# A change to a kernel

A Trainium2 kernel in raw Bass. Each change is traced through the code before it is run; then its result is given, and at the end why.

## The inputs

From the reference program:

~~~python
D_MODEL = 2048
BATCH = 1
SEQ = 512
DEPTH = 1
CHUNK = 64
N_BRANCH = 4
BRANCH_W = D_MODEL // 4
GMLP_BLOCK = 128
GMLP_GROUPS = 4
GMLP_GW = BRANCH_W // GMLP_GROUPS
HEAD_DIM = 64
N_Q_HEADS = BRANCH_W // HEAD_DIM
N_KV_HEADS = 2
Q_PER_KV = N_Q_HEADS // N_KV_HEADS
WINDOW = 128
WIN_CHUNKS = WINDOW // CHUNK
POOL_WINDOWS = (2, 4, 8, 16)
POOL_GROUPS = 4
POOL_GW = BRANCH_W // POOL_GROUPS
POOL_OUT_GW = D_MODEL // POOL_GROUPS
CONV_W = 31
D_FF = -(-8 * D_MODEL // (3 * 256)) * 256
IN_A = 2 * BRANCH_W
IN_B_Q = N_Q_HEADS * HEAD_DIM
IN_B_KV = N_KV_HEADS * HEAD_DIM
IN_B = IN_B_Q + 2 * IN_B_KV
IN_C = BRANCH_W
IN_D = 2 * BRANCH_W
D_IN = IN_A + IN_B + IN_C + IN_D
NEG = float(np.finfo(np.float32).min)
kernel_name = "hybrid_gated_parallel_mixers_chunk_causal"
_drawn_inputs = setup_inputs
def setup_inputs(seed: int = 0) -> dict:
    key = jax.random.key(seed)
    ks = jax.random.split(key, 32)
    L, D = DEPTH, D_MODEL
    def nrm(k, shape, scale):
        return jax.random.normal(k, shape, jnp.float32) * scale
    def gain(k, shape):
        return 1.0 + nrm(k, shape, 0.05)
    return {
        "x": nrm(ks[0], (BATCH, SEQ, D), 1.0),
        "norm_mix_pre": gain(ks[1], (L, D)),
        "norm_mix_post": gain(ks[2], (L, D)),
        "norm_ffn_pre": gain(ks[3], (L, D)),
        "norm_ffn_post": gain(ks[4], (L, D)),
        "w_in": nrm(ks[5], (L, D, D_IN), D ** -0.5),
        "a_vnorm_g": gain(ks[6], (L, BRANCH_W)),
        "a_vnorm_b": nrm(ks[7], (L, BRANCH_W), 0.02),
        "a_w_s": nrm(ks[8], (L, GMLP_GROUPS, GMLP_BLOCK, GMLP_BLOCK), GMLP_BLOCK ** -0.5),
        "a_b_s": gain(ks[9], (L, GMLP_GROUPS, GMLP_BLOCK)),
        "a_w_out": nrm(ks[10], (L, BRANCH_W, D), BRANCH_W ** -0.5),
        "b_sinks": nrm(ks[11], (L, N_Q_HEADS), 0.5),
        "b_w_out": nrm(ks[12], (L, BRANCH_W, D), BRANCH_W ** -0.5),
        "c_w_map": nrm(ks[13], (L, POOL_GROUPS, POOL_GW, POOL_OUT_GW), POOL_GW ** -0.5),
        "c_scale": gain(ks[14], (L, D)),
        "d_w_dw": nrm(ks[15], (L, CONV_W, BRANCH_W), CONV_W ** -0.5),
        "d_b_dw": nrm(ks[16], (L, BRANCH_W), 0.02),
        "d_ln_g": gain(ks[17], (L, BRANCH_W)),
        "d_ln_b": nrm(ks[18], (L, BRANCH_W), 0.02),
        "d_w_out": nrm(ks[19], (L, BRANCH_W, D), BRANCH_W ** -0.5),
        "w_gate": nrm(ks[20], (L, N_BRANCH, D, D), D ** -0.5),
        "b_gate": nrm(ks[21], (L, N_BRANCH, D), 0.02),
        "w_o": nrm(ks[22], (L, D, D), D ** -0.5),
        "w_ffn_in": nrm(ks[23], (L, D, 2 * D_FF), D ** -0.5),
        "w_ffn_out": nrm(ks[24], (L, D_FF, D), D_FF ** -0.5),
    }
def setup_inputs(seed=0):
    import zlib
    import numpy as np
    out = dict(_drawn_inputs(seed))
    spreads = {}
    factors = {'a_vnorm_g': 3.343,
     'a_vnorm_b': 8.0,
     'a_b_s': 3.03,
     'b_sinks': 8.0,
     'd_b_dw': 3.766,
     'd_ln_g': 2.732,
     'd_ln_b': 8.0,
     'b_gate': 8.0}
    for name, (base, spread) in spreads.items():
        noise = np.random.default_rng([zlib.crc32(name.encode()), seed]).standard_normal(out[name].shape)
        drawn = base * np.exp(spread * noise) if base else spread * noise
        out[name] = __import__('jax').numpy.asarray(drawn.astype(out[name].dtype))
    for name, factor in factors.items():
        out[name] = (out[name] * factor).astype(out[name].dtype)
    return out
~~~

## The kernel

This version passes the check below. Parts that the changes do not touch are left out, as marked.

~~~python
from contextlib import ExitStack
import numpy as np
import concourse.bass as bass
from concourse import mybir
F32 = mybir.dt.float32
F16 = mybir.dt.float16
I32 = mybir.dt.int32
ALU = mybir.AluOpType
ACT = mybir.ActivationFunctionType
AX = mybir.AxisListType
P = 128
D = 2048
S = 512
HS = S // 2
KT = D // P
KP = KT // 2
# ... lines 17 to 19 left out
DFF = 5632
FT = DFF // P
# ... lines 22 to 36 left out
WSCALE = 256.0
UNSCALE = 1.0 / WSCALE
UW = KP * P
STAGES, RING = 8, 4
SU = 7
N_IN = 13
PAIRS = KT // 2
C_D, C_B, C_AV, C_AU, C_C = 0, 4, 7, 9, 11
BRANCHES = (3, 1, 0, 2)
PLAIN_O, PLAIN_FFN = 2, 4
PIECES = (8, 7, 7)
PIECE_AT = (0, 8, 15)
NX = len(PIECES) * PAIRS
# ... lines 50 to 55 left out
U_F = O_UNIT[PAIRS - 1] + SU
U_FS = U_F + 4 * (PLAIN_FFN - 1)
U_X = U_FS + SU * (FT - PLAIN_FFN)
U_END = U_X + SU * NX
Q_X = 4 * N_IN + 20 * PAIRS + 4 * PAIRS + 4 * FT
CS_G, CS_O = 0, 4 * (PAIRS - 1)
CS_F = CS_O + PAIRS - PLAIN_O
CS_X = CS_F + FT - PLAIN_FFN
E_G, E_O = N_IN, N_IN + 4
E_F = E_O + PAIRS
UNIT_AT, UNIT_W, UNIT_SUMS, FREED = [], [], [], []
def plain_units(widths):
    for w in widths:
        FREED.append(len(UNIT_AT) + 1)
        UNIT_AT.append(len(FREED) - 1)
        UNIT_W.append(w)
        UNIT_SUMS.append(0)
def strassen_units(cs, width=UW, order=range(7)):
    u, q = len(UNIT_AT), len(FREED)
    UNIT_AT.extend([(q, q + 2, q + 2, q, q + 1, q + 3, q + 3)[i] for i in order])
# ... lines 76 to 81 stand in the diff
    plain_units((UW,) * 4 + ((2 * P,) if b == 2 else (UW,)))
for jj in range(1, PAIRS):
    for j, b in enumerate(BRANCHES):
        strassen_units(CS_G + 4 * (jj - 1) + j)
        plain_units((2 * P,) if b == 2 else (UW,))
for _ in range(PLAIN_O):
    plain_units((UW,) * 4)
for c in range(PLAIN_O, PAIRS):
    if c >= PAIRS - 4:
        plain_units((UW,))
    assert len(UNIT_AT) == O_UNIT[c]
    strassen_units(CS_O + c - PLAIN_O)
assert len(UNIT_AT) == U_F
# ... lines 95 to 105 stand in the diff
for q in range(len(FREED)):
    slot = q % STAGES if q < Q_X else X_SLOTS[(q - Q_X) % 5]
    had = [r for r in range(max(0, q - 2 * STAGES), q) if SLOT[r] == slot]
    SLOT.append(slot)
    PREV.append(had[-1] if had else None)
    LANDS.append(16 + (LANDS[had[-1]] if had else 0))
DONE = [None] * U_END
FIRST_FFN = [(E_UNIT + [U_F + i for i in range(4)])[n] for n in (0, 4, 1, 5, 2, 3, 6, 7)]
for n, u in enumerate([u for u in range(U_F) if u not in E_UNIT] + FIRST_FFN + list(range(U_F + 4, U_END))):
    DONE[u] = n + 1
RING_UNITS = [u for u in range(U_END) if u not in E_UNIT]
# ... lines 117 to 132 left out
    def up(self):
        self.n += 1
        return self.n
    def now(self):
        return self.n
def at(base, per_turn=0, turn=None):
    return base if turn is None else turn * per_turn + base
def block_program(nc, x, w_in, w_gate, w_branch, w_c, w_o, w_ffn_in, w_ffn_out, vecs_d, rows_d, ws_d,
                  out, x2_spill, t_spill, y_spill):
    with ExitStack() as ctx:
        def sb(name, shape, dt):
            return ctx.enter_context(nc.sbuf_tensor(name, shape, dt))
        def sem(name):
            return ctx.enter_context(nc.semaphore(name))
        K2 = KT * S
        b2 = BT * S
        stage = sb("stage", [P, STAGES, UW], F32)
        wq = sb("wq", [P, RING, 2, UW], F16)
        region_t = sb("region_t", [P, K2], F32)
        region_f = sb("region_f", [P, K2 + K2 + K2 // 2 + K2], F32)
        work = sb("work", [P, 2304], F32)
        vecs = sb("vecs", [P, NV], F32)
        ident = sb("ident", [P, P], F32)
# ... lines 156 to 162 stand in the diff
        lnstat = sb("lnstat", [P, NB, 6], F32)
        lnmv = sb("lnmv", [P, NB, 2], F32)
        lnrs = sb("lnrs", [P, NB], F32)
        smax = sb("smax", [P, 2, 8], F32)
        poolfix = sb("poolfix", [P, 4, 16], F32)
        posi = sb("posi", [P, 16], I32)
        warm = sb("warm", [P, 1], F32)
# ... lines 170 to 174 left out
        H, O, E, X = 0, K2, 2 * K2, 2 * K2 + K2 // 2
# ... lines 176 to 179 left out
        t_ffn = view(region_f, H + 12 * S, 4 * S, F32, "p (u q s) -> p u q s", u=2, q=4)
# ... lines 181 to 206 left out
        h2 = merged
# ... lines 208 to 217 left out
        tset = view(region_t, 0, K2, F16, "p (q i l s) -> p q i l s", q=4, i=KP, l=2)
# ... lines 219 to 222 left out
        cb = view(work, 3 * HS, 2 * S, F32, "p (t s) -> p t s", t=2)
# ... lines 224 to 240 left out
        Q1, Q2, Q3, Q4 = 4, 5, 2, 3
        Y_BANK = 6
        x_landed = [sem(f"x_landed{i}") for i in range(PAIRS)]
        vecs_landed, rows_landed, ws_landed = sem("vecs_landed"), sem("rows_landed"), sem("ws_landed")
        landed = [sem(f"landed{i}") for i in range(STAGES)]
        res_landed = [sem(f"res_landed{i}") for i in range(2)]
        x2_spilled, x2_landed = sem("x2_spilled"), [sem(f"x2_landed{i}") for i in range(4)]
        out_stored = sem("out_stored")
        t_spilled, y_spilled, y_landed = sem("t_spilled"), sem("y_spilled"), [sem(f"y_landed{i}") for i in range(2)]
        t_back = [[sem(f"t_back{p}_{q}") for q in range(4)] for p in range(3)]
        consts_ready, ident_zero, ident_ready, posi_ready = (
# ... lines 252 to 257 stand in the diff
        x_squared, sq_ready, sq_used = sem("x_squared"), sem("sq_ready"), sem("sq_used")
        sum_ready, rms_ready, rinv_ready = sem("sum_ready"), sem("rms_ready"), sem("rinv_ready")
        irms_ready, rinv_copied = sem("irms_ready"), sem("rinv_copied")
        h_hi, h_lo, rinv_scaled = sem("h_hi"), sem("h_lo"), sem("rinv_scaled")
        gate_open, qk_hi, gelu_ready, gate_scaled = sem("gate_open"), sem("qk_hi"), sem("gelu_ready"), sem("gate_scaled")
        mix_scaled = sem("mix_scaled")
        glu_ready = sem("glu_ready")
        conv_added, csq_added = sem("conv_added"), sem("csq_added")
        conv_done, mean_done, centered, csq_ready, var_done, cstd_ready, cnorm_ready, silu_ready, d_hi, d_lo = (
            sem(n) for n in ("conv_done", "mean_done", "centered", "csq_ready", "var_done",
                             "cstd_ready", "cnorm_ready", "silu_ready", "d_hi", "d_lo"))
        vt_done, vt_ready, s_done, s_used, s_shift, exp_ready, prob_ready, pt_done, pt_ready = (
            sem(n) for n in ("vt_done", "vt_ready", "s_done", "s_used", "s_shift", "exp_ready",
                             "prob_ready", "pt_done", "pt_ready"))
        pv_done, b_hi, b_lo = sem("pv_done"), sem("b_hi"), sem("b_lo")
        qk_lo, vt_lo, pt_lo = sem("qk_lo"), sem("vt_lo"), sem("pt_lo")
        av_done, av_used, lnvar_ready, lnstd_ready, vn_ready, sv_done, au_ready, a_hi, a_lo = (
            sem(n) for n in ("av_done", "av_used", "lnvar_ready", "lnstd_ready", "vn_ready",
                             "sv_done", "au_ready", "a_hi", "a_lo"))
        win_ready, win_used, c_hi, c_lo = (
            sem(n) for n in ("win_ready", "win_used", "c_hi", "c_lo"))
        y_used, merged_ready, m_hi, m_lo = (
            sem(n) for n in ("y_used", "merged_ready", "m_hi", "m_lo"))
        osq_ready, osq_used, osum_ready = sem("osq_ready"), sem("osq_used"), sem("osum_ready")
        tail_sq, y_dve = sem("tail_sq"), sem("y_dve")
        x2_ready, x2sq_used, f_gate, f_silu, f_ready, f_hi, f_lo, y_scaled, y_pool, y_sum, y_act = (
            sem(n) for n in ("x2_ready", "x2sq_used", "f_gate", "f_silu", "f_ready", "f_hi", "f_lo",
                             "y_scaled", "y_pool", "y_sum", "y_act"))
        fs_made, fs_hi, fs_lo, fscale_ready, mean2_ready = (
            sem(n) for n in ("fs_made", "fs_hi", "fs_lo", "fscale_ready", "mean2_ready"))
        p1_kept, y_made, y_kept = sem("p1_kept"), sem("y_made"), sem("y_kept")
        act_step, dve_step, pool_step = sem("act_step"), sem("dve_step"), sem("pool_step")
# ... lines 290 to 298 left out
        def _(sp):
            def load(q, src, width=UW):
                if PREV[q] is not None:
                    sp.wait_ge(lo_ready, FREED[PREV[q]])
                sp.dma_start(stage[:, SLOT[q], 0:width], src).then_inc(landed[SLOT[q]], 16)
# ... lines 304 to 347 left out
            def load_x(n, j):
                w = PIECES[n % 3] * P
# ... lines 350 to 357 left out
            last = U_X - SU
            for j in range(4):
                load_x(0, j)
            sp.wait_ge(t_spilled, 16 * PIECE_AT[2])
# ... lines 362 to 373 stand in the diff
            bring_sums(1, 1)
            sp.wait_ge(unit_done, DONE[last + 5])
            bring_sums(1, 2)
            load_x(1, 1)
            sp.wait_ge(unit_done, DONE[last + 6])
# ... lines 379 to 391 left out
            def bring_x2(r, u):
                sp.wait_ge(x2_spilled, 128)
                sp.wait_ge(unit_done, DONE[u])
                some = slice(8 * (r % 2), 8 * (r % 2) + 8)
                sp.dma_start(x2b[:, r // 2, some, :], x2_spill[:, r // 2, some, :]).then_inc(x2_landed[r], 16)
            for n in range(3, NX):
                u = U_X + SU * (n - 1)
                for j in range(4):
                    load_x(n, j)
                    if n % 3 == 1 and j == 2:
                        c = n // 3 - 1
                        sp.wait_ge(y_kept, 2 * c + 2)
                        sp.dma_start(y_spill[:, 2 * c:2 * c + 2, :], cb).then_inc(y_spilled, 16)
# ... lines 405 to 410 left out
            sp.wait_ge(unit_done, DONE[U_END - 2 * SU - 1])
            sp.wait_ge(y_spilled, 16 * (PAIRS - 1))
            sp.dma_start(ffn[:, 0:12, :], y_spill[:, 0:12, :]).then_inc(y_landed[0], 16)
            sp.wait_ge(unit_done, DONE[U_END - SU - 1])
# ... lines 415 to 435 left out
        def _(pool):
# ... lines 437 to 455 left out
            for i in range(BT):
                pool.wait_ge(gate_open, i + 1)
                nc.gpsimd.tensor_tensor(glu[:, i, :], squares[:, 2 * (i % 2), :], squares[:, 2 * (i % 2) + 1, :],
                                        ALU.mult).then_inc(glu_ready, 1)
            pool.wait_ge(evicted1, C_C + 2)
            for g in range(BT):
# ... lines 462 to 464 left out
                for k in range(g + 1):
# ... lines 466 to 468 left out
                    step.up()
                    last = nc.gpsimd.tensor_tensor(dst[:, d:S], src[:, d:S], src[:, 0:S - d], ALU.add)
                    last.then_inc(pool_step, 1)
                    pool.wait_ge(pool_step, step.up())
# ... lines 473 to 478 stand in the diff
                    nc.gpsimd.memset(std[:, :], 0.0).then_inc(pool_step, 1)
                    pool.wait_ge(pool_step, step.up())
                    for b in range(PAIRS):
                        pool.wait_ge(sq_ready, b + 1)
                        nc.gpsimd.tensor_tensor(std[:, :], std[:, :], squares[:, 2 * (b % 2), :], ALU.add).then_inc(pool_step, 1)
# ... lines 484 to 489 stand in the diff
                    pool.wait_ge(sum_ready, 2)
                nc.gpsimd.memset(std[:, :], 0.0).then_inc(pool_step, 1)
                pool.wait_ge(pool_step, step.up())
                for p in range(PAIRS):
                    for t in range(2):
# ... lines 495 to 498 left out
                        nc.gpsimd.tensor_tensor(std[:, :], std[:, :], src, ALU.add).then_inc(osq_used, 1)
# ... lines 500 to 502 left out
            for i, first, n, half in POOL_ADDS:
                pool.wait_ge(y_scaled, i + 1)
                some = x2_part(first, n, half)
                nc.gpsimd.tensor_tensor(some, some, part(ffn, first, n, half), ALU.add).then_inc(y_pool, 1)
        @block.scalar
# ... lines 508 to 515 stand in the diff
                    dst = wq_e[:, E_UNIT.index(u), 0, 0:UNIT_W[u]]
                elif 4 <= u < 8:
                    dst = wq_t[:, u - 4, 0, 0:UNIT_W[u]]
                else:
                    dst = wq[:, WSLOT[u], 0, 0:UNIT_W[u]]
                    if u >= RING:
                        act.wait_ge(unit_done, DONE[WPREV[u]])
                nc.scalar.activation(dst, stage[:, SLOT[q], 0:UNIT_W[u]], ACT.Copy, scale=WSCALE).then_inc(hi_ready, 1)
            def hi_chunk(n):
                for q in range(4 * n, 4 * n + 4):
                    act.wait_ge(landed[q % STAGES], 16 * (q // STAGES + 1))
                act.wait_ge(unit_done, DONE[4 * (n - 2) + 3])
                dst = (wq_t if n % 2 else wq)[:, :, 0, :]
                nc.scalar.activation(dst, stage[:, 4 * (n % 2):4 * (n % 2) + 4, :], ACT.Copy, scale=WSCALE).then_inc(hi_ready, 4)
            def mean_root(src, n, eps, done, value, ready):
                act.wait_ge(done, value)
                nc.scalar.activation(std[:, :], src, ACT.Sqrt, scale=1.0 / n, bias=eps).then_inc(ready, 1)
            def norm_root(i, src, done, value, eps=RMS_EPS):
                act.wait_ge(done, value)
# ... lines 535 to 686 left out
            def keep_product(u, cs, i):
                act.wait_ge(unit_done, DONE[u])
                if cs >= 1:
                    act.wait_ge(c_read, 3 * (cs - 1) + (3, 3, 2)[i])
                nc.scalar.activation(copies[:, i, :], psum[:, Q1, 0:HS], ACT.Copy).then_inc(copied, 1)
# ... lines 692 to 802 left out
            def t_high_ffn(i):
                act.wait_ge(t_made, 2 * KP + i + 1)
                nc.scalar.activation(tset[:, :, i, 0, :], t_ffn[:, i % 2, :, :], ACT.Copy).then_inc(t_hi, 1)
            def silu(j):
                act.wait_ge(f_gate, j + 1)
                nc.scalar.activation(cb[:, 0, :], cb[:, 0, :], ACT.Silu, scale=UNSCALE).then_inc(f_silu, 1)
# ... lines 809 to 848 left out
                hi(u + 8 + i)
            def ffn_chunk(c):
                u, cs = U_FS + SU * (c - PLAIN_FFN), CS_F + c - PLAIN_FFN
                keep_product(u, cs, 1)
# ... lines 853 to 860 stand in the diff
                    f_high(c // 2 - 1)
                hi(u + 7)
                keep_product(u + 4, cs, 2)
                hi(u + 8)
                hi(u + 9)
                hi(u + 10)
            for c in range(PLAIN_FFN, FT):
                ffn_chunk(c)
            def keep_p1(c):
                act.wait_ge(unit_done, DONE[U_X + SU * (3 * c + 2) + 4])
# ... lines 871 to 873 left out
            def y_tile(c, t):
# ... lines 875 to 877 left out
                nc.scalar.activation(o_square, cb[:, t, :], ACT.Square, scale=UNSCALE).then_inc(osq_ready, 1)
# ... lines 879 to 941 left out
        def _(dve):
            step, adds = Count(), Count()
            V = nc.vector
            def lo(u):
# ... lines 946 to 953 left out
                V.scalar_tensor_tensor(out=slot[:, 1, 0:w], in0=stage[:, SLOT[q], 0:w], scalar=WSCALE,
                                       in1=slot[:, 0, 0:w], op0=ALU.mult, op1=ALU.subtract).then_inc(lo_ready, 1)
            def lo_chunk(n):
                slots = wq_t if n % 2 else wq
                dve.wait_ge(hi_ready, 4 * n + 4)
                V.scalar_tensor_tensor(out=slots[:, :, 1, :], in0=stage[:, 4 * (n % 2):4 * (n % 2) + 4, :], scalar=WSCALE,
                                       in1=slots[:, :, 0, :], op0=ALU.mult, op1=ALU.subtract).then_inc(lo_ready, 4)
            def quarters(u):
                return [stage[:, SLOT[UNIT_AT[u] + i], 0:UNIT_W[u]] for i in range(4)]
            def make_s3(u, cs):
                a, c, d, b = quarters(u)
                for q in (UNIT_AT[u], UNIT_AT[u] + 1):
                    dve.wait_ge(landed[SLOT[q]], LANDS[q])
                V.tensor_tensor(c, a, c, ALU.subtract).then_inc(sums_made, 1)
            def make_s2(u, cs):
                a, c, d, b = quarters(u)
                dve.wait_ge(lo_ready, u + 2)
                dve.wait_ge(sums_made, 4 * cs + 1)
                V.tensor_tensor(d, d, c, ALU.subtract).then_inc(sums_made, 1)
            def make_s1(u, cs):
                a, c, d, b = quarters(u)
                dve.wait_ge(sums_made, 4 * cs + 2)
                V.tensor_tensor(a, a, d, ALU.add).then_inc(sums_made, 1)
            def make_s4(u, cs):
                a, c, d, b = quarters(u)
                dve.wait_ge(lo_ready, u + 6)
                V.tensor_tensor(b, b, d, ALU.subtract).then_inc(sums_made, 1)
            def c22_c21(u, cs):
                dve.wait_ge(unit_done, DONE[u + 3])
                dve.wait_ge(copied, 3 * cs + 3)
                V.tensor_tensor(cb[:, 1, 0:HS], psum[:, Q3, 0:HS], copies[:, 2, :], ALU.add).then_inc(c_read, 1)
                V.tensor_tensor(cb[:, 1, HS:S], psum[:, Q2, 0:HS], copies[:, 2, :], ALU.add).then_inc(c_read, 1)
            def c12_c11(u, cs):
# ... lines 987 to 992 stand in the diff
                V.tensor_tensor(t[:, 0, :], t[:, 1, :], t[:, 0, :], ALU.subtract).then_inc(dve_step, 1)
                dve.wait_ge(dve_step, step.up())
                V.tensor_tensor(t[:, 1, :], t[:, 1, :], t[:, 2, :], ALU.subtract).then_inc(dve_step, 1)
                dve.wait_ge(dve_step, step.up())
                V.tensor_tensor(t[:, 3, :], t[:, 3, :], t[:, 1, :], ALU.subtract).then_inc(t_made, 1)
            def t_low(i, t, done):
                dve.wait_ge(t_hi, done)
                V.tensor_tensor(tset[:, :, i, 1, :], t, tset[:, :, i, 0, :], ALU.subtract).then_inc(t_lo, 1)
# ... lines 1001 to 1007 left out
            for v0, v1 in ((V_POST, V_FPRE), (V_FPOST, V_BG)):
                V.tensor_scalar(vecs[:, v0:v1], vecs[:, v0:v1], UNSCALE, None, ALU.mult).then_inc(cs_ready, 1)
# ... lines 1010 to 1022 left out
            def x_low(b):
                for k in (2 * b, 2 * b + 1):
                    dve.wait_ge(h_hi, k + 1)
                    hk = tile_set(h, k)
                    V.scalar_tensor_tensor(out=hk[:, :, 1, :], in0=x_in[:, k, :].rearrange("p (h s) -> p h s", h=2),
                                           scalar=vecs[:, V_PRE + k:V_PRE + k + 1], in1=hk[:, :, 0, :],
                                           op0=ALU.mult, op1=ALU.subtract).then_inc(h_lo, 1)
            def add_squares(b):
# ... lines 1031 to 1033 left out
                V.tensor_tensor(x_squares[:, 0, :, :], x_squares[:, 0, :, :], x_squares[:, SQ_SLOT[b], :, :],
                                ALU.add).then_inc(sq_used, 1)
# ... lines 1036 to 1353 left out
            def gate(jj, j):
                u, cs = U_G + GU * (jj - 1) + (SU + 1) * j, CS_G + 4 * (jj - 1) + j
                following = (u + SU + 1, cs + 1) if cs + 1 < CS_O else None
# ... lines 1357 to 1411 left out
            def o_chunk(c):
                u, cs = O_UNIT[c], CS_O + c - PLAIN_O
                v = O_UNIT[c + 1] if c + 1 < PAIRS else U_F
                following = (v, cs + 1) if c + 1 < PAIRS else None
# ... lines 1416 to 1444 left out
            def add_x(k, n):
                dve.wait_ge(mix_scaled, k + n)
                V.tensor_tensor(res[:, k:k + n, :], res[:, k:k + n, :], mix[:, k:k + n, :], ALU.add).then_inc(x2_ready, n)
# ... lines 1448 to 1450 left out
            def h2_low(k):
# ... lines 1452 to 1454 left out
                V.scalar_tensor_tensor(out=hk[:, :, 1, :], in0=res[:, k, :].rearrange("p (h s) -> p h s", h=2),
                                       scalar=vecs[:, V_FPRE + k:V_FPRE + k + 1], in1=hk[:, :, 0, :],
                                       op0=ALU.mult, op1=ALU.subtract).then_inc(h_lo, 1)
# ... lines 1458 to 1476 left out
            def evict_ffn(c):
# ... lines 1478 to 1481 left out
                dve.wait_ge(unit_done, DONE[last - 2 if c >= 2 else last])
                V.tensor_tensor(cb[:, 0, :], psum[:, bank, :], rinv_sb[:, :], ALU.mult).then_inc(f_gate, 1)
            def f_product(c):
                if c < PLAIN_FFN:
                    dve.wait_ge(unit_done, DONE[U_F + 4 * c - 1 if c else E_UNIT[3]])
                    up = psum[:, FFN_BANK[c] + 1, :]
                else:
                    dve.wait_ge(c_read, 3 * (CS_F + c - PLAIN_FFN) + 2)
                    up = cb[:, 1, :]
                dve.wait_ge(f_silu, c + 1)
                if c >= 4:
# ... lines 1493 to 1499 stand in the diff
                dve.wait_ge(f_ready, 2 * i + 2)
                dve.wait_ge(f_hi, i + 1)
                V.tensor_tensor(f[:, i, :, 1, :], t[:, 2:5, :], f[:, i, :, 0, :], ALU.subtract).then_inc(f_lo, 1)
            def f_sum(i):
                f_sum_321(i)
                f_sum_4(i)
            def f_sum_321(i):
                t = f_pair[i % 2]
                dve.wait_ge(f_lo, i + 1)
                V.tensor_tensor(t[:, 2, :], t[:, 1, :], t[:, 2, :], ALU.subtract).then_inc(dve_step, 1)
                dve.wait_ge(dve_step, step.up())
                V.tensor_tensor(t[:, 0:2, :], t[:, 3, :].unsqueeze(1).to_broadcast([P, 2, HS]), t[:, 1:3, :],
                                ALU.subtract).then_inc(fs_made, 1)
            def f_sum_4(i):
                t = f_pair[i % 2]
                dve.wait_ge(fs_made, 2 * i + 1)
                V.tensor_tensor(t[:, 3, :], t[:, 4, :], t[:, 1, :], ALU.subtract).then_inc(fs_made, 1)
            def f_sums_low(i):
                dve.wait_ge(fs_hi, i + 1)
# ... lines 1519 to 1525 stand in the diff
            lo(u)
            lo(u + 1)
            x_sums(0)
# ... lines 1529 to 1534 left out
            inverse_root(3, beside_root)
            V.tensor_copy(rinv_sb[:, :], rinv).then_inc(rinv_copied, 1)
            V.tensor_reduce(fscale[:, 0:1], psum[:, 7, NB:2 * NB], AX.X, ALU.add).then_inc(dve_step, 1)
            dve.wait_ge(dve_step, step.up())
# ... lines 1539 to 1550 stand in the diff
            x_sums(3)
            lo(u + 3)
            x_low(3)
            evict_ffn(1)
# ... lines 1555 to 1565 left out
            f_sums_low(0)
            x_low(6)
            evict_ffn(2)
            x_sums(7)
# ... lines 1570 to 1594 stand in the diff
                if c % 2:
                    f_sums_low(c // 2 - 1)
# ... lines 1597 to 1604 stand in the diff
                c12_c11(u, cs)
                dve.wait_ge(c_read, 3 * cs + 3)
                V.tensor_tensor(cb[:, 0, :], cb[:, 0, :], rinv_sb[:, :], ALU.mult).then_inc(f_gate, 1)
                lo(u + 10)
            for c in range(PLAIN_FFN, FT):
                ffn_chunk(c)
            def y_sums(c, part):
                b = 4 * (c % 2)
                if part == 0:
                    dve.wait_ge(unit_done, DONE[U_X + SU * (3 * c + 2) + 4])
                    dve.wait_ge(p1_kept, c + 1)
                    V.tensor_tensor(copies[:, 0, :], psum[:, b, HS:S], copies[:, 1, :], ALU.add).then_inc(dve_step, 1)
                    dve.wait_ge(dve_step, step.up())
                    V.tensor_tensor(copies[:, 2, :], psum[:, b + 2, 0:HS], copies[:, 0, :], ALU.add).then_inc(dve_step, 1)
                    V.tensor_tensor(copies[:, 0, :], psum[:, b + 1, 0:HS], copies[:, 0, :], ALU.add).then_inc(dve_step, 1)
# ... lines 1620 to 1623 left out
                    V.tensor_tensor(cb[:, 1, :].rearrange("p (h s) -> p h s", h=2),
                                    psum[:, b + 1, :].rearrange("p (h s) -> p h s", h=2),
                                    copies[:, 2, :].unsqueeze(1).to_broadcast([P, 2, HS]), ALU.add).then_inc(y_made, 1)
                else:
                    dve.wait_ge(unit_done, DONE[U_X + SU * (3 * c + 2) + 6])
                    V.tensor_tensor(cb[:, 0, :].rearrange("p (h s) -> p h s", h=2),
# ... lines 1630 to 1636 stand in the diff
                make_s4(u, cs)
                if n == 0:
                    f_product(FT - 1)
                if following:
                    make_s3(*following)
# ... lines 1642 to 1645 left out
                if following:
# ... lines 1647 to 1651 left out
                if following:
                    lo(u + 8)
                    make_s2(*following)
                    make_s1(*following)
                    lo(u + 9)
                if n % 3 == 2:
                    y_sums(n // 3, 1)
# ... lines 1659 to 1665 stand in the diff
                lo(u + 6)
                dve.wait_ge(unit_done, DONE[u + 2])
                dve.wait_ge(p1_kept, c + 1)
                V.tensor_tensor(copies[:, 0, :], psum[:, b, HS:S], copies[:, 1, :], ALU.add).then_inc(dve_step, 1)
                dve.wait_ge(unit_done, DONE[u + 3])
                dve.wait_ge(dve_step, step.up())
                V.tensor_tensor(copies[:, 2, :], psum[:, b + 2, 0:HS], copies[:, 0, :], ALU.add).then_inc(dve_step, 1)
                dve.wait_ge(dve_step, step.up())
                dve.wait_ge(y_spilled, 16 * c)
                V.tensor_tensor(cb[:, 1, HS:S], psum[:, b + 1, HS:S], copies[:, 2, :], ALU.add).then_inc(y_made, 1)
                dve.wait_ge(unit_done, DONE[u + 4])
                V.tensor_tensor(cb[:, 0, HS:S], psum[:, b + 3, HS:S], copies[:, 1, :], ALU.add).then_inc(y_made, 1)
                dve.wait_ge(unit_done, DONE[u + 5])
                V.tensor_tensor(cb[:, 1, 0:HS], psum[:, b + 1, 0:HS], copies[:, 2, :], ALU.add).then_inc(y_made, 1)
                V.tensor_tensor(copies[:, 0, :], psum[:, b + 1, 0:HS], copies[:, 0, :], ALU.add).then_inc(dve_step, 1)
                last_root(1)
                dve.wait_ge(dve_step, step.up())
                dve.wait_ge(unit_done, DONE[u + 6])
                V.tensor_tensor(cb[:, 0, 0:HS], psum[:, b + 3, 0:HS], copies[:, 0, :], ALU.add).then_inc(y_made, 1)
# ... lines 1685 to 1688 left out
            def scale_y(i):
# ... lines 1690 to 1699 left out
                V.tensor_tensor(part(ffn, first, 4, half), part(ffn, first, 4, half),
                                r.unsqueeze(1).to_broadcast([P, 4, HS]), ALU.mult).then_inc(y_scaled, 1)
            def add_x2(i):
# ... lines 1703 to 1705 left out
                V.tensor_tensor(x2_part(first, n, half), x2_part(first, n, half), part(ffn, first, n, half),
                                ALU.add).then_inc(y_dve, 1)
# ... lines 1708 to 1718 left out
        def _(pe):
# ... lines 1720 to 1918 left out
            def product(u, bank, x, start):
                for i in range(KP):
                    last = three_half(bank, wq[:, WSLOT[u]], i * P, x(i), start and i == 0, i == KP - 1)
                last.then_inc(unit_done, 1)
            def strassen(s, u, cs, first=False, units=0, chunks=0, turn=None):
                pe.wait_ge(lo_ready, at(u + 1, units, turn))
                if not first:
                    pe.wait_ge(copied, at(3 * cs, 3 * chunks, turn))
                product(u, Q1, lambda i: s[:, 1, 0, i], True)
                pe.wait_ge(lo_ready, at(u + 2, units, turn))
                if not first:
                    pe.wait_ge(c_read, at(3 * cs - 1, 3 * chunks, turn))
                product(u + 1, Q2, lambda i: tset[:, 3, i], True)
                pe.wait_ge(lo_ready, at(u + 3, units, turn))
                pe.wait_ge(copied, at(3 * cs + 1, 3 * chunks, turn))
                product(u + 2, Q1, lambda i: tset[:, 1, i], False)
                pe.wait_ge(lo_ready, at(u + 4, units, turn))
                if not first:
                    pe.wait_ge(c_read, at(3 * cs, 3 * chunks, turn))
                product(u + 3, Q3, lambda i: tset[:, 2, i], True)
                pe.wait_ge(lo_ready, at(u + 5, units, turn))
                pe.wait_ge(copied, at(3 * cs + 2, 3 * chunks, turn))
                product(u + 4, Q1, lambda i: tset[:, 0, i], False)
                pe.wait_ge(lo_ready, at(u + 6, units, turn))
                product(u + 5, Q4, lambda i: s[:, 1, 1, i], True)
# ... lines 1944 to 1949 stand in the diff
            pe.wait_ge(h_hi, 1)
            keep_clock(4)
            first_chunk()
            second_chunk()
# ... lines 1954 to 1961 left out
            for j in range(4):
# ... lines 1963 to 1969 left out
                pe.wait_ge(lo_ready, u + 5)
# ... lines 1971 to 1980 left out
            def pair_stage(jj, first=False):
                for j in range(4):
                    u, cs = U_G + GU * (jj - 1) + (SU + 1) * j, CS_G + 4 * (jj - 1) + j
                    strassen(h, u, cs, first and j == 0)
                    pe.wait_ge(lo_ready, u + SU + 1)
# ... lines 1986 to 2008 left out
            for c in (2, 3):
                u = U_F + 4 * (c - 1)
                if c == 3:
                    pe.wait_ge(f_ready, 1)
                plain_tile(u, 0, h2, wq, bank=FFN_BANK[c])
                plain_tile(u + 2, 1, h2, wq, bank=FFN_BANK[c])
            pe.wait_ge(t_lo, 3 * KP)
# ... lines 2016 to 2022 stand in the diff
                for i in range(n):
                    xi = x(i)
                    mm(to, w[:, 0, i * P:i * P + P], xi[:, 0, :], start=first and i == 0, stop=False, skip_group_check=True)
                    mm(to, w[:, 0, i * P:i * P + P], xi[:, 1, :], start=False, stop=False, skip_group_check=True)
                    done = mm(to, w[:, 1, i * P:i * P + P], xi[:, 0, :], start=False, stop=last and i == n - 1,
                              skip_group_check=True)
                done.then_inc(unit_done, 1)
            def x_piece(n):
                c, p = n // 3, n % 3
                u, b, pairs, k = U_X + SU * n, 4 * (c % 2), PIECES[p], PIECE_AT[p]
                def inputs(j, of):
                    pe.wait_ge(lo_ready, u + j + 1)
# ... lines 2035 to 2038 left out
                if n == 0:
                    pe.wait_ge(f_ready, PLAIN_FFN)
# ... lines 2041 to 2050 left out
                if n == 0:
                    pe.wait_ge(c_read, 3 * CS_X)
# ... lines 2053 to 2058 left out
            def last_piece():
                c, u, b, pairs, k = PAIRS - 1, U_END - SU, 4 * ((PAIRS - 1) % 2), PIECES[2], PIECE_AT[2]
                pe.wait_ge(lo_ready, u + 1)
                half_product(u, b, 0, pairs, lambda i: f[:, k + i, 0], False, True)
                pe.wait_ge(lo_ready, u + 2)
                half_product(u + 1, b + 1, 1, pairs, lambda i: sums_tile(2, 3, i), False, True)
                pe.wait_ge(lo_ready, u + 3)
                half_product(u + 2, b, 1, pairs, lambda i: sums_tile(2, 1, i), False, True)
                pe.wait_ge(lo_ready, u + 4)
                half_product(u + 3, b + 2, 0, pairs, lambda i: sums_tile(2, 0, i), False, True)
                pe.wait_ge(lo_ready, u + 5)
# ... lines 2070 to 2076 left out
                pe.wait_ge(lo_ready, u + 6)
# ... lines 2078 to 2080 left out
                pe.wait_ge(lo_ready, u + 7)
# ... lines 2082 to 2113 left out
def _halves(w):
    w = w.reshape(KP, 2, P, -1, 2, P)
    return np.ascontiguousarray(w.transpose(3, 4, 1, 2, 0, 5)).reshape(-1, 4, P, UW)
def _by_k(w):
# ... lines 2118 to 2123 stand in the diff
    a = {k: np.asarray(v) for k, v in inputs.items()}
    cols = np.arange
    o_b, o_c, o_d = 2 * BW, 2 * BW + 768, 2 * BW + 768 + BW
    order = [np.r_[o_d + i * P:o_d + i * P + P, o_d + BW + i * P:o_d + BW + i * P + P] for i in range(BT)]
# ... lines 2128 to 2131 left out
    w_in = np.concatenate([_by_k(proj[:, order[:2 * P]]), _halves(proj[:, order[2 * P:]])]).reshape(-1, P, UW)
    w_gate = np.stack([_halves(a["w_gate"][0, b]) for b in BRANCHES], axis=1)
    w_gate[1:] = w_gate[1:, :, STRASSEN_ORDER]
    w_branch = np.stack([a[n][0][r].reshape(BT, P, PAIRS, 2 * P).transpose(2, 1, 0, 3).reshape(PAIRS, P, UW)
                         for n, r in (("d_w_out", cols(BW)), ("b_w_out", heads), ("a_w_out", cols(BW)))], axis=1)
    w_c = a["c_w_map"][0].reshape(BT, P, 2, 2 * P).transpose(0, 2, 1, 3).reshape(PAIRS, P, 2 * P)
    w_o = _halves(a["w_o"][0])
    w_o[PLAIN_O:] = w_o[PLAIN_O:, STRASSEN_ORDER]
    w_o = w_o.reshape(-1, P, UW)
# ... lines 2141 to 2147 stand in the diff
    w_ffn_out = np.concatenate([down[:, :, STRASSEN_ORDER, k:k + n].reshape(PAIRS, P, -1)
                                for k, n in zip(PIECE_AT, PIECES)], axis=2)
    def by_tile(v):
        return v.reshape(-1, P).T
# ... lines 2152 to 2155 left out
    x = a["x"][0].T.reshape(KT, P, S).transpose(1, 0, 2)
    ws = a["a_w_s"][0].transpose(2, 0, 1)
    arrays = {"x_t": x, "w_in_chunks": w_in, "w_gate_chunks": w_gate, "w_branch_chunks": w_branch, "w_c_chunks": w_c,
              "w_o_chunks": w_o, "w_ffn_in_chunks": w_ffn_in, "w_ffn_out_chunks": w_ffn_out,
# ... lines 2160 to 2171 left out
~~~

## The check

Each version is built for the chip and then run in the instruction-level simulator with its race detector on. The run must end, and the outputs must be finite and agree with the reference within bounds. A version can fail by a data race, a semaphore race, a deadlock, NaN or inf, wrong values, a read of memory that it has not written, or a refusal by the build. The simulator fills memory that was never written with NaN and refuses most reads of bytes that still belong to an earlier tile.

## Change 1, to the kernel above

~~~diff
--- before.py
+++ after.py
@@ -76,6 +76,12 @@
     UNIT_SUMS.extend([(0, 0, 4 * cs + 2, 4 * cs + 3, 4 * cs + 1, 0, 4 * cs + 4)[i] for i in order])
     UNIT_W.extend((width,) * SU)
     FREED.extend((u + 4, u + 5, u + 7, u + 7))
+def added_units(width=UW):
+    u, q = len(UNIT_AT), len(FREED)
+    UNIT_AT.extend((q + 1, q + 3, q, q + 3, q + 1, q + 2, q + 3))
+    UNIT_SUMS.extend((0,) * SU)
+    UNIT_W.extend((width,) * SU)
+    FREED.extend((u + 3, u + 5, u + 6, u + 7))
 for _ in range(N_IN):
     plain_units((UW,) * 4)
 for b in BRANCHES:
@@ -95,11 +101,11 @@
 for _ in range(PLAIN_FFN - 1):
     plain_units((UW,) * 4)
 for c in range(FT - PLAIN_FFN):
-    strassen_units(CS_F + c)
+    added_units()
 assert len(UNIT_AT) == U_X and len(FREED) == Q_X
 for n in range(NX - 1):
-    strassen_units(CS_X + n, PIECES[n % 3] * P)
-strassen_units(CS_X + NX - 1, PIECES[-1] * P, (0, 1, 2, 4, 5, 3, 6))
+    strassen_units(CS_F + n, PIECES[n % 3] * P)
+strassen_units(CS_F + NX - 1, PIECES[-1] * P, (0, 1, 2, 4, 5, 3, 6))
 assert len(UNIT_AT) == U_END
 X_SLOTS = (4, 5, 6, 7, 0)
 SLOT, PREV, LANDS = [], [], []
@@ -156,7 +162,7 @@
         ones = sb("ones", [P, P], F32)
         rms = sb("rms", [P, 4, NB], F32)
         irms = sb("irms", [P, 4, NB], F32)
-        fscale = sb("fscale", [P, 2], F32)
+        fscale = sb("fscale", [P, 3], F32)
         mean2 = sb("mean2", [P, NB], F32)
         rinv_sb = sb("rinv_sb", [P, S], F32)
         std = sb("std", [P, S], F32)
@@ -252,6 +258,7 @@
             sem("consts_ready"), sem("ident_zero"), sem("ident_ready"), sem("posi_ready"))
         cs_ready, wst_masked = sem("cs_ready"), sem("wst_masked")
         hi_ready, lo_ready, sums_made, unit_done = sem("hi_ready"), sem("lo_ready"), sem("sums_made"), sem("unit_done")
+        cd_added, quarters_added = sem("cd_added"), sem("quarters_added")
         copied, c_read, sig_ready, sig_used = sem("copied"), sem("c_read"), sem("sig_ready"), sem("sig_used")
         t_made, t_hi, t_lo, v_made = sem("t_made"), sem("t_hi"), sem("t_lo"), sem("v_made")
         evicted0, evicted1 = sem("evicted0"), sem("evicted1")
@@ -362,12 +369,11 @@
             sp.wait_ge(unit_done, U_FS)
             bring_sums(1, 3)
             load_x(1, 0)
-            sp.wait_ge(unit_done, DONE[last + 1])
+            sp.wait_ge(unit_done, DONE[last + 2])
             bring_sums(0, 3)
-            sp.wait_ge(unit_done, DONE[last + 2])
+            sp.wait_ge(unit_done, DONE[last + 3])
             bring_sums(0, 1)
             spill_sums(FP - 2)
-            sp.wait_ge(unit_done, DONE[last + 3])
             bring_sums(0, 2)
             sp.wait_ge(unit_done, DONE[last + 4])
             bring_sums(0, 0)
@@ -473,6 +479,26 @@
                     src = dst
                 pool.wait_ge(posi_ready, 2)
                 nc.gpsimd.tensor_tensor(src[:, 0:16], src[:, 0:16], poolfix[:, g, :], ALU.mult).then_inc(win_ready, 1)
+            def add_quarter(c, u, i, done):
+                q = UNIT_AT[u]
+                nc.gpsimd.dma_start(stage[:, SLOT[q], :], w_ffn_in[4 * c + i], accum_op=ALU.add).then_inc(done, 16)
+            def sum_cd(c):
+                u = U_FS + SU * (c - PLAIN_FFN) + 1
+                q = UNIT_AT[u]
+                pool.wait_ge(landed[SLOT[q]], LANDS[q])
+                add_quarter(c, u, 0, cd_added)
+            def add_quarters():
+                sum_cd(PLAIN_FFN)
+                for c in range(PLAIN_FFN, FT):
+                    u = U_FS + SU * (c - PLAIN_FFN)
+                    pool.wait_ge(lo_ready, u + 1)
+                    add_quarter(c, u + 4, 3, quarters_added)
+                    pool.wait_ge(lo_ready, u + 2)
+                    add_quarter(c, u + 3, 1, quarters_added)
+                    pool.wait_ge(lo_ready, u + 4)
+                    add_quarter(c, u + 6, 2, quarters_added)
+                    if c + 1 < FT:
+                        sum_cd(c + 1)
             for phase in range(2):
                 if phase == 1:
                     pool.wait_ge(osum_ready, 1)
@@ -484,6 +510,7 @@
                         pool.wait_ge(pool_step, step.up())
                         nc.gpsimd.tensor_tensor(std[:, :], std[:, :], squares[:, 2 * (b % 2) + 1, :], ALU.add).then_inc(x2sq_used, 1)
                         pool.wait_ge(x2sq_used, b + 1)
+                    add_quarters()
                 if phase == 0:
                     pool.wait_ge(m_lo, KT)
                 else:
@@ -508,8 +535,13 @@
         def _(act):
             def hi(u):
                 q = UNIT_AT[u]
+                c, i = (u - U_FS) // SU, (u - U_FS) % SU
                 if UNIT_SUMS[u]:
                     act.wait_ge(sums_made, UNIT_SUMS[u])
+                elif U_FS <= u < U_X and i == 1:
+                    act.wait_ge(cd_added, 16 * (c + 1))
+                elif U_FS <= u < U_X and i in (3, 4, 6):
+                    act.wait_ge(quarters_added, 48 * c + (48 if i == 6 else 32))
                 else:
                     act.wait_ge(landed[SLOT[q]], LANDS[q])
                 if u in E_UNIT:
@@ -853,8 +885,8 @@
                 hi(u + 4)
                 silu(c - 1)
                 hi(u + 5)
-                keep_product(u + 2, cs, 0)
                 hi(u + 6)
+                keep_product(u + 3, cs, 0)
                 if c % 2:
                     f_sums_high(c // 2 - 1)
                 else:
@@ -987,6 +1019,16 @@
                 dve.wait_ge(unit_done, DONE[u + 6])
                 V.tensor_tensor(cb[:, 0, :].rearrange("p (h s) -> p h s", h=2), psum[:, Q3:Q4 + 1, 0:HS],
                                 copies[:, 0:2, :], ALU.add).then_inc(c_read, 1)
+            def sum_halves_signed(t):
+                V.tensor_tensor(t[:, 2, :], t[:, 2, :], t[:, 0, :], ALU.subtract).then_inc(dve_step, 1)
+                dve.wait_ge(dve_step, step.up())
+                V.tensor_tensor(t[:, 0, :], t[:, 1, :], t[:, 0, :], ALU.subtract).then_inc(dve_step, 1)
+                dve.wait_ge(dve_step, step.up())
+                V.scalar_tensor_tensor(out=t[:, 1, :], in0=t[:, 2, :], scalar=-1.0, in1=t[:, 1, :],
+                                       op0=ALU.mult, op1=ALU.subtract).then_inc(dve_step, 1)
+                dve.wait_ge(dve_step, step.up())
+                V.scalar_tensor_tensor(out=t[:, 3, :], in0=t[:, 1, :], scalar=-1.0, in1=t[:, 3, :],
+                                       op0=ALU.mult, op1=ALU.subtract).then_inc(t_made, 1)
             def sum_halves(t):
                 V.tensor_tensor(t[:, 2, :], t[:, 0, :], t[:, 2, :], ALU.subtract).then_inc(dve_step, 1)
                 dve.wait_ge(dve_step, step.up())
@@ -1493,7 +1535,7 @@
                     dve.wait_ge(fs_lo, c // 2 - 1)
                 at_ = 3 if c % 2 else 1
                 V.scalar_tensor_tensor(out=f_pair[c // 2 % 2][:, at_:at_ + 2, :], in0=up.rearrange("p (h s) -> p h s", h=2),
-                                       scalar=fscale[:, 1:2], in1=cb[:, 0, :].rearrange("p (h s) -> p h s", h=2),
+                                       scalar=fscale[:, 1:2] if c < PLAIN_FFN else fscale[:, 2:3], in1=cb[:, 0, :].rearrange("p (h s) -> p h s", h=2),
                                        op0=ALU.mult, op1=ALU.mult).then_inc(f_ready, 1)
             def f_low(i):
                 t = f_pair[i % 2]
@@ -1519,7 +1561,7 @@
                 V.tensor_tensor(f_sums[:, :, 1, :], f_pair[i % 2][:, 0:4, :], f_sums[:, :, 0, :], ALU.subtract).then_inc(fs_lo, 1)
             def x_sums(i):
                 dve.wait_ge(v_made, 2 * i + 2)
-                sum_halves(t_ffn[:, i % 2])
+                sum_halves_signed(t_ffn[:, i % 2])
             def x_low(i):
                 t_low(i, t_ffn[:, i % 2], 2 * KP + i + 1)
             u = U_F + 4
@@ -1539,12 +1581,13 @@
             V.reciprocal(fscale[:, 0:1], fscale[:, 0:1]).then_inc(dve_step, 1)
             dve.wait_ge(dve_step, step.up())
             V.tensor_scalar(fscale[:, 1:2], fscale[:, 0:1], S * UNSCALE, None, ALU.mult).then_inc(fscale_ready, 1)
+            V.tensor_scalar(fscale[:, 2:3], fscale[:, 0:1], -S * UNSCALE, None, ALU.mult).then_inc(fscale_ready, 1)
             V.tensor_scalar(mean2[:, :], rms[:, 2, :], fscale[:, 0:1], None, ALU.mult).then_inc(dve_step, 1)
             dve.wait_ge(dve_step, step.up())
             V.scalar_tensor_tensor(out=mean2[:, :], in0=mean2[:, :], scalar=D * RMS_EPS * S * S, in1=mean2[:, :],
                                    op0=ALU.mult, op1=ALU.mult).then_inc(mean2_ready, 1)
             dve.wait_ge(rinv_copied, 1)
-            dve.wait_ge(fscale_ready, 1)
+            dve.wait_ge(fscale_ready, 2)
             evict_ffn(0)
             x_low(2)
             f_product(0)
@@ -1570,25 +1613,21 @@
             lo(u + 7)
             f_product(2)
             x_low(7)
-            make_s3(U_FS, CS_F)
             lo(u + 8)
             lo(u + 9)
-            make_s2(U_FS, CS_F)
-            make_s1(U_FS, CS_F)
             lo(u + 10)
             lo(u + 11)
             evict_ffn(3)
             def ffn_chunk(c):
                 u, cs = U_FS + SU * (c - PLAIN_FFN), CS_F + c - PLAIN_FFN
-                following = (u + SU, cs + 1)
                 lo(u + 4)
                 lo(u + 5)
-                make_s4(u, cs)
                 if c % 2:
                     f_sum_4(c // 2 - 1)
                 f_product(c - 1)
                 lo(u + 6)
-                make_s3(*following)
+                if c + 1 == FT:
+                    make_s3(U_X, CS_F)
                 lo(u + 7)
                 dve.wait_ge(f_ready, c)
                 c22_c21(u, cs)
@@ -1597,8 +1636,9 @@
                 else:
                     f_low(c // 2 - 1)
                 lo(u + 8)
-                make_s2(*following)
-                make_s1(*following)
+                if c + 1 == FT:
+                    make_s2(U_X, CS_F)
+                    make_s1(U_X, CS_F)
                 lo(u + 9)
                 if c % 2 == 0:
                     f_sum_321(c // 2 - 1)
@@ -1630,7 +1670,7 @@
                                     psum[:, b + 3, :].rearrange("p (h s) -> p h s", h=2),
                                     copies[:, 0:2, :], ALU.add).then_inc(y_made, 1)
             def x_piece(n):
-                u, cs = U_X + SU * n, CS_X + n
+                u, cs = U_X + SU * n, CS_F + n
                 following = (u + SU, cs + 1) if n + 1 < NX else None
                 lo(u + 4)
                 lo(u + 5)
@@ -1659,7 +1699,7 @@
                 if following:
                     lo(u + 10)
             def last_piece():
-                c, u, cs, b = PAIRS - 1, U_END - SU, CS_X + NX - 1, 4 * ((PAIRS - 1) % 2)
+                c, u, cs, b = PAIRS - 1, U_END - SU, CS_F + NX - 1, 4 * ((PAIRS - 1) % 2)
                 lo(u + 4)
                 lo(u + 5)
                 make_s4(u, cs)
@@ -1944,6 +1984,26 @@
                 pe.wait_ge(lo_ready, at(u + 7, units, turn))
                 pe.wait_ge(c_read, at(3 * cs + 1, 3 * chunks, turn))
                 product(u + 6, Q3, lambda i: s[:, 0, 1, i], False)
+            def strassen_added(s, u, cs, units, chunks, turn):
+                pe.wait_ge(lo_ready, at(u + 1, units, turn))
+                pe.wait_ge(copied, at(3 * cs, 3 * chunks, turn))
+                product(u, Q1, lambda i: s[:, 1, 0, i], True)
+                pe.wait_ge(lo_ready, at(u + 2, units, turn))
+                pe.wait_ge(c_read, at(3 * cs, 3 * chunks, turn))
+                product(u + 1, Q3, lambda i: tset[:, 2, i], True)
+                pe.wait_ge(lo_ready, at(u + 3, units, turn))
+                product(u + 2, Q2, lambda i: tset[:, 3, i], True)
+                pe.wait_ge(lo_ready, at(u + 4, units, turn))
+                pe.wait_ge(copied, at(3 * cs + 1, 3 * chunks, turn))
+                product(u + 3, Q1, lambda i: tset[:, 1, i], False)
+                pe.wait_ge(lo_ready, at(u + 5, units, turn))
+                pe.wait_ge(copied, at(3 * cs + 2, 3 * chunks, turn))
+                product(u + 4, Q1, lambda i: tset[:, 0, i], False)
+                pe.wait_ge(lo_ready, at(u + 6, units, turn))
+                product(u + 5, Q4, lambda i: s[:, 1, 1, i], True)
+                pe.wait_ge(lo_ready, at(u + 7, units, turn))
+                pe.wait_ge(c_read, at(3 * cs + 1, 3 * chunks, turn))
+                product(u + 6, Q3, lambda i: s[:, 0, 1, i], False)
             pe.wait_ge(consts_ready, 4)
             pe.wait_ge(ident_ready, 1)
             keep_clock(14)
@@ -2016,7 +2076,7 @@
             pe.wait_ge(f_ready, 3)
             with pe.Fori(0, (FT - PLAIN_FFN) // 4) as turn:
                 for c in range(4):
-                    strassen(h2, U_FS + SU * c, CS_F + c, False, 4 * SU, 4, turn)
+                    strassen_added(h2, U_FS + SU * c, CS_F + c, 4 * SU, 4, turn)
             def half_product(u, bank, half, n, x, first, last):
                 to = psum[:, bank, half * HS:half * HS + HS]
                 w = wq[:, WSLOT[u]]
@@ -2118,6 +2178,7 @@
     w = w.reshape(4, 4, P, -1, 2, P)
     return np.ascontiguousarray(w.transpose(3, 0, 2, 1, 4, 5)).reshape(-1, 4, P, UW)
 STRASSEN_ORDER = [0, 2, 3, 1]
+ADDED_ORDER = [3, 0, 1, 2]
 def kernel(**inputs):
     from concourse import bacc
     from concourse.bass_utils import run_bass_kernel_spmd
@@ -2141,7 +2202,7 @@
     gu = np.concatenate([np.r_[j * P:j * P + P, DFF + j * P:DFF + j * P + P] for j in range(FT)])
     up = a["w_ffn_in"][0][:, gu]
     w_ffn_in = _halves(up)
-    w_ffn_in[PLAIN_FFN:] = w_ffn_in[PLAIN_FFN:, STRASSEN_ORDER]
+    w_ffn_in[PLAIN_FFN:] = w_ffn_in[PLAIN_FFN:, ADDED_ORDER]
     w_ffn_in[:2] = _by_k(up[:, :4 * P])
     w_ffn_in = w_ffn_in.reshape(-1, P, UW)
     down = a["w_ffn_out"][0].reshape(FP, 2, P, PAIRS, 2, P).transpose(3, 2, 4, 1, 0, 5).reshape(PAIRS, P, 4, FP, P)
~~~

### Trace

1. The hunks in order.
 - `added_units`: UNIT_AT, UNIT_SUMS and FREED for the 40 FFN chunks. The x pieces move to sums numbering `CS_F + n`.
 - `fscale` grows to [P,3]. New semaphores `cd_added` and `quarters_added`.
 - SP: waits before `bring_sums(0,3)` and `(0,1)` move by one unit.
 - Pool: accumulating DMAs into `stage`, issued in phase 1.
 - ACT: `hi` waits, and `keep_product(u + 3, cs, 0)` after `hi(u + 6)`.
 - DVE: `sum_halves_signed`, `fscale[:, 2:3]`, `fscale_ready` 2, FFN `make_s*` removed except before U_X.
 - PE: `strassen_added` on banks 4, 2, 5, 4, 4, 3, 2. Host: ADDED_ORDER.

2. Weight quarters. `_halves` gives index 2*m + k, so a11=0, a12=1 (gate) and a21=2, a22=3 (up). ADDED_ORDER [3,0,1,2] puts a22 in q, a11 in q+1, a12 in q+2, a21 in q+3. Flat DRAM rows 4c+0..3 hold the same. The units are:
 - u0: q+1 = a11.
 - u1: q+3 plus row 0 = a21+a22.
 - u2: q = a22.
 - u3: q+3 plus row 1 = a21+a22+a11.
 - u4: q+1 plus row 3 = a11+a21.
 - u5: q+2 = a12.
 - u6: q+3 plus row 2 = all four.

3. Is a plus where S2 = A21+A22-A11 stood an error? The old sums start from t0=B12, t1=B22, t2=B11, t3=B21 and give T1 in slot 2, T3 in 0, T2 in 1, B21-T2 in 3. The signed form gives t2 = B11-B12 = -T1, t0 = T3, t1 = T1-B22 = -T2, t3 = T2-B21. Take the up rows as negated: S1 = -(a21+a22), S2 = -(a21+a22+a11), S3 = a11+a21, S4 = a12+a11+a21+a22. Then S1*T1 = (a21+a22)(-T1), S2*T2 = (sum)(-T2), and S3*T3 and S4*B22 have plain signs. The last, A22*(B21-T2), becomes a22*(T2-B21). Each matches the slot used. Gate comes out positive and up negated. `fscale[:, 2:3]` holds -S*UNSCALE for c >= 4, while plain chunks keep `[:, 1:2]`, and they read h2 rather than tset. Signs agree.

4. In-place hazards in `sum_halves_signed`: each step waits `dve_step` before the next, and t0 is overwritten only after t2 has read it. The last op reads t1 after its wait. `fscale[:, 2:3]` is written before `fscale_ready` reaches 2, which DVE awaits. Two [P,HS] SBUF inputs and an immediate -1.0 are legal.

5. PSUM. u0 writes P1 in bank 4. u1 starts bank 2 after `c_read` 3cs, when the previous `c12_c11` has read banks 2 and 3. u2 starts bank 5, whose read came at 3cs-1. u3 adds to bank 4 after `copied` 3cs+1 (copies[1]=P1). u4 adds after 3cs+2 (copies[0]=P1+P6). u6 adds to bank 2 after `c_read` 3cs+1, when C22 has read P5. `c22_c21` waits u+3, which covers u1 and u2. In the Fori, turn*12+3cs and turn*28+u+k step by four chunks; ten turns cover 40.

6. Could the earlier start on bank 2 hit plain chunk 3, whose FFN_BANK is unseen? Before the loop `f_ready` 3 frees chunks 0..2. Chunk 3 waits `f_ready` 1 first, which suggests it reuses chunk 0's banks. The old code also wrote bank 2 at U_FS+3 on `lo_ready` U_FS+4, which DVE emits before `evict_ffn(3)`, so chunk 3 on bank 2 would already have been unordered. The earlier start adds no reader that the old waits protected.

7. Stage writes by DMA, first chunk (c=0 in `hi`).
 - `sum_cd` waits `landed` for q+3, then `cd_added` 16; `hi(u+1)` waits 16.
 - Row 3 goes into q+1 after `lo_ready` u+1, so both conversions of a11 are finished.
 - Row 1 goes into q+3 after `lo_ready` u+2.
 - `hi(u+3)` waits `quarters_added` 32.
 - Row 2 goes in after `lo_ready` u+4; `hi(u+6)` waits 48.

8. Can 32 be met by partial increments? Only two DMAs are then in flight, and 32 is their full sum. Row 2 is issued after `hi(u+3)` passed, and the next chunk's first add after `lo_ready` u+8, hence after 48. A middle chunk, c=20: base 960, waits 992 and 1008. Last, c=39: 1904 and 1920; `cd_added` 640. The same chain keeps one `cd_added` DMA outstanding. The Trainium skill's DMA page allows accumulate on GpSimd only, and warns that accumulates on the same bytes need a completion wait. The two q+3 adds after the first are separated through `hi` and `lo`.

9. Slots. FREED is u+3, u+5, u+6, u+7: last uses are u2, u4, u5, u6. It is increasing, so in-order SP loads do not block. Q_X = 420, so the last chunk has slots 0..3 and the x loads take 4, 5, 6, 7, 0. Slot 0 waits for `lo_ready` past unit 2.

10. Deadlock. ACT `hi(u+6)` needs Pool's row 2, which needs `lo(u+3)`, issued in the previous chunk; its ring slot needs unit u+2, and PE reaches that without copies[0]. `keep_product(u+3)` then releases u+4. `hi(u+8)` needs `sum_cd(c+1)`, whose load needs chunk c-1 freed. `hi(u+10)` needs `lo(u+7)` and `lo(u+8)`; `lo(u+8)` needs `c22_c21`, whose third copy ACT made before `hi(u+8)`, and `f_low`, whose `f_high` is earlier too.

11. First entry: `hi(U_FS+3)` needs `lo(U_FS+1)`. The old `hi(U_FS+2)` needed `make_s2`, itself after `lo(U_FS+1)`, so ACT already issued everything earlier. Pool reaches `add_quarters` after its x2 squares and signals `x2sq_used` before it. Its next work, the y squares, starts in the x pieces.

12. Sums numbering. FFN no longer increments `sums_made`; U_X uses 4*CS_F+1..4 in UNIT_SUMS and `make_s*`. In the last chunk `make_s3(U_X)` precedes `lo(u+7)`, `make_s2` follows `lo(u+8)`=U_X+1, and `make_s1` precedes `lo(u+10)`. `c_read` and `copied` still count FFN chunks, so PE's `3 * CS_X` stands.

13. SP tail: tset 3 is last read by unit +2, tset 1 by +3, tset 2 by +1, tset 0 by +4. The waits are +2, +3, +3, +4. `bring_sums` targets are unseen, but the moved waits match the moved readers.

14. `fscale` grows by 4 bytes per partition. NV is unseen, so the total cannot be formed.

15. The riskiest new access is the row 1 and row 2 accumulation into q+3, closed by `pool.wait_ge(lo_ready, u + 2)` and `pool.wait_ge(lo_ready, u + 4)` with the 32 and 48 thresholds. Signs, banks and counts agree, so the forecast is a pass, with some doubt left for unseen lines.

Verdict before the run: it passes the check (chance of passing: 84 in 100).

### Result

The version passed the check. It also gave the right result on a Trainium2 chip.

## Why change 1 passed

A near version failed with a data race:

~~~text
RaceCondition: Single-core race (core 0)
WRITE(region_t) without proper synchronization with prior op READ(region_t) which is PE instruction #15441, but this WRITE is only synchronized with PE instructions through #15438. The current op is SDMA packets on HWDGE queue of SP (qSPDynamicHW) engines 0,1,2,3,4,5,6,7,8,9,10,11,12,13,14,15 (#467 on engine 0).
Prior Instruction I-20470 :  PE Matmult out=[dt.float32@psum_set+2560:[[4096, 128], [1, 256]]] in=[dt.float16@region_t_set+12288:[[16384, 128], [1, 256]], dt.float16@wq_set+3072:[[8192, 128], [1, 128]]] start_tensor_calc=False stop_tensor_calc=False tile_size=(128, 128) tile_position=(0, 0) 
[cut]
~~~

From that version to this one:

~~~diff
--- before.py
+++ after.py
@@ -370,10 +370,9 @@
             bring_sums(1, 3)
             load_x(1, 0)
-            sp.wait_ge(unit_done, DONE[last + 1])
+            sp.wait_ge(unit_done, DONE[last + 2])
             bring_sums(0, 3)
-            sp.wait_ge(unit_done, DONE[last + 2])
+            sp.wait_ge(unit_done, DONE[last + 3])
             bring_sums(0, 1)
             spill_sums(FP - 2)
-            sp.wait_ge(unit_done, DONE[last + 3])
             bring_sums(0, 2)
             sp.wait_ge(unit_done, DONE[last + 4])
~~~

The easiest break is the order in which the last FFN chunk stops reading `tset`, since SP overwrites that region while PE still works. `strassen_added` moves `tset[:, 3, i]` from unit u+1 to u+2 and `tset[:, 1, i]` from u+2 to u+3. `sp.wait_ge(unit_done, DONE[last + 2])` before `bring_sums(0, 3)`, and `DONE[last + 3]` before `bring_sums(0, 1)`, follow those readers.

The near version still waited for `DONE[last + 1]` before `bring_sums(0, 3)`. Its message names an SP DMA write to `region_t` against PE #15441, ordered only through #15438. The reader's offset 12288 is quarter 3 (3 × 4096 fp16 elements), and PSUM 2560 is bank 5, which is `Q2`: the product at u+2. #15441 is likely the third matmul of that unit, #15438 the last of u+1. The rule, from the code and the message: the DMA's wait must cover the last PE unit that reads the overwritten quarter. If `bring_sums(0, 1)` overwrites quarter 1, as its arguments suggest, its wait for `DONE[last + 2]` was a second hazard of the same kind; it was not run separately.

The accumulating DMAs also hold. Row 1 goes into q+3 after `lo_ready` u+2, row 2 after u+4, and `hi` waits for 48c+32 and 48c+48, the full sums of the increments issued.

The trace in hindsight. The forecast was right. Step 13 decided it: last readers +2, +3, +1, +4 for tset 3, 1, 2, 0 against waits +2, +3, +3, +4. Its targets came from left-out `bring_sums` lines; the near message now confirms quarter 3 for the first. Steps 7 to 9 recount: 960, 992 and 1008 at c=20; 1904, 1920 and 640 at c=39; Q_X is 420. Step 3's signs hold, and the output check agrees. Step 6 rested on the unseen `FFN_BANK` and argued partly from the old order; the simulator pass settles that doubt for its race check. Step 14 left the space total open, and the build accepted it.

To carry over. When the products of a Strassen chunk are reordered, list the last unit that reads each `tset` quarter and compare it with the `unit_done` wait before each DMA that overwrites that quarter.
